# A change to a kernel

A Trainium2 kernel in Tile. Each change is traced through the code before it is run; then its result is given, and at the end why.

## The inputs

From the reference program:

~~~python
D_MODEL = 1024
BATCH = 1
SEQ = 256
DEPTH = 2
D_MIX = D_MODEL
HEAD_DIM = 64
A_HEADS = 6
A_DIM = A_HEADS * HEAD_DIM
IDX_HEADS = 4
IDX_DIM = 64
TOPK_MAX = 256
Q_BLOCK = 128
B_HEADS = 6
B_DK = 64
B_DV = 64
B_DIM = B_HEADS * B_DV
HGRN_CHUNK = 64
C_GROUPS = 4
C_DIM = D_MIX - A_DIM - B_DIM
C_GROUP_DIM = C_DIM // C_GROUPS
C_CHUNK = 128
ROPE_THETA = 10000.0
F_DENSE = 2816
N_EXPERTS = 8
TOP_K = 2
F_EXPERT = 3584
N_DENSE = (DEPTH + 1) // 2
N_MOE = DEPTH // 2
EPS = 1e-6
IN_WIDTHS = (A_DIM, HEAD_DIM, HEAD_DIM, IDX_HEADS * IDX_DIM, IDX_DIM, IDX_HEADS, B_HEADS * B_DK, B_HEADS * B_DK, B_HEADS * B_DV, B_HEADS * B_DV, 2 * C_DIM)
IN_DIM = sum(IN_WIDTHS)
kernel_name = "hybrid_dsa_hgrn2_gmlp_moe_block"
_drawn_inputs = setup_inputs
def setup_inputs(seed: int = 0) -> dict:
    key = jax.random.key(seed)
    ks = jax.random.split(key, 24)
    nrm = lambda k, shape, s: jax.random.normal(k, shape, jnp.float32) * s
    x = nrm(ks[0], (BATCH, SEQ, D_MODEL), 1.0)
    c = nrm(ks[1], (BATCH, D_MODEL), 1.0)
    offsets = jax.random.randint(ks[2], (BATCH, 1), 0, 4096, dtype=jnp.int32)
    positions = offsets + jnp.arange(SEQ, dtype=jnp.int32)[None, :]
    return {
        "x": x,
        "c": c,
        "positions": positions,
        "w_ada": nrm(ks[3], (DEPTH, D_MODEL, 6 * D_MODEL), 0.5 * D_MODEL ** -0.5),
        "b_ada": nrm(ks[4], (DEPTH, 6 * D_MODEL), 0.02),
        "g_norm_mix": 1.0 + nrm(ks[5], (DEPTH, D_MODEL), 0.02),
        "g_norm_ffn": 1.0 + nrm(ks[6], (DEPTH, D_MODEL), 0.02),
        "w_in": nrm(ks[7], (DEPTH, D_MODEL, IN_DIM), D_MODEL ** -0.5),
        "w_out": nrm(ks[8], (DEPTH, D_MIX, D_MODEL), D_MIX ** -0.5),
        "hgrn_lb_logits": nrm(ks[9], (DEPTH, B_HEADS * B_DK), 0.5),
        "hgrn_out_norm": 1.0 + nrm(ks[10], (DEPTH, B_DV), 0.02),
        "gmlp_vnorm_g": 1.0 + nrm(ks[11], (DEPTH, C_DIM), 0.02),
        "gmlp_vnorm_b": nrm(ks[12], (DEPTH, C_DIM), 0.02),
        "gmlp_w_s": nrm(ks[13], (DEPTH, C_GROUPS, C_CHUNK, C_CHUNK), C_CHUNK ** -0.5),
        "gmlp_b_s": 1.0 + nrm(ks[14], (DEPTH, C_GROUPS, C_CHUNK), 0.02),
        "ffn_w_gate": nrm(ks[15], (N_DENSE, D_MODEL, F_DENSE), D_MODEL ** -0.5),
        "ffn_w_up": nrm(ks[16], (N_DENSE, D_MODEL, F_DENSE), D_MODEL ** -0.5),
        "ffn_w_down": nrm(ks[17], (N_DENSE, F_DENSE, D_MODEL), F_DENSE ** -0.5),
        "moe_w_router": nrm(ks[18], (N_MOE, D_MODEL, N_EXPERTS), D_MODEL ** -0.5),
        "moe_w_gate": nrm(ks[19], (N_MOE, N_EXPERTS, D_MODEL, F_EXPERT), D_MODEL ** -0.5),
        "moe_w_up": nrm(ks[20], (N_MOE, N_EXPERTS, D_MODEL, F_EXPERT), D_MODEL ** -0.5),
        "moe_w_down": nrm(ks[21], (N_MOE, N_EXPERTS, F_EXPERT, D_MODEL), F_EXPERT ** -0.5),
        "g_final": 1.0 + nrm(ks[22], (D_MODEL,), 0.02),
    }
def setup_inputs(seed=0):
    import zlib
    import numpy as np
    out = dict(_drawn_inputs(seed))
    spreads = {}
    factors = {'g_norm_mix': 3.318,
     'g_norm_ffn': 3.084,
     'hgrn_out_norm': 7.275,
     'gmlp_vnorm_g': 8.0,
     'gmlp_vnorm_b': 23.982,
     'gmlp_b_s': 8.0,
     'g_final': 8.046}
    for name, (base, spread) in spreads.items():
        noise = np.random.default_rng([zlib.crc32(name.encode()), seed]).standard_normal(out[name].shape)
        drawn = base * np.exp(spread * noise) if base else spread * noise
        out[name] = __import__('jax').numpy.asarray(drawn.astype(out[name].dtype))
    for name, factor in factors.items():
        out[name] = (out[name] * factor).astype(out[name].dtype)
    return out
~~~

## The kernel

This version passes the check below. Parts that the changes do not touch are left out, as marked.

~~~python
import math
from contextlib import ExitStack
import concourse.bass as bass
import concourse.tile as tile
from concourse import mybir
from concourse._compat import with_exitstack
F32 = mybir.dt.float32
F32R = mybir.dt.float32r
BF16 = mybir.dt.bfloat16
I32 = mybir.dt.int32
U32 = mybir.dt.uint32
AF = mybir.ActivationFunctionType
OP = mybir.AluOpType
AX = mybir.AxisListType
PSUM = bass.MemoryType.PSUM
P = 128
S = 256
D = 1024
KC = D // P
NL = 2
F_DENSE = 2816
F_EXP = 3584
NE = 8
# ... lines 24 to 29 left out
GROUPS = "bf bg bq iq tb aq cu cv".split()
C_ID, C_TRI, C_ONE, C_IOTA = (P * i for i in range(4))
C_MEAN = 4 * P
C_I8 = C_MEAN + 1
C_HALF = C_I8 + NE
C_FRQ = C_HALF + 1
C_SGN = C_FRQ + 1
C_W = C_SGN + 1
F_SW32, F_SW64, F_INV, F_TRIL = (P * i for i in range(4))
F_RST = 4 * P
F_BLK = F_RST + S
F_W = F_BLK + 2
NEG = -1.0e30
ORDER = ["bf bg bq iq ada ada tb ada aq cu cv ada", "bf iq bq tb aq cu bg cv"]
# ... lines 44 to 51 stand in the diff
TWO_PI_A = 6.28125
TWO_PI_B = 0.0019350051879882812
TWO_PI_C = 2.0 * math.pi - TWO_PI_A - TWO_PI_B
@with_exitstack
def trunk(ctx: ExitStack, tc: tile.TileContext, I, out):
    nc = tc.nc
    V, A, G, T = nc.vector, nc.scalar, nc.gpsimd, nc.tensor
    base = ctx.enter_context(tc.tile_pool(name="base", bufs=1))
# ... lines 60 to 67 stand in the diff
    ps = ctx.enter_context(tc.tile_pool(name="ps", bufs=1, space=PSUM))
    def ph(name, w=512):
        return ps.tile([P, 512], F32, tag="ph", name=name, bufs=2)[:, :w]
    def pt(name, w=512):
        return ps.tile([P, 512], F32, tag="pt", name=name, bufs=2)[:, :w]
    def pb(name, w=512):
        return ps.tile([P, 512], F32, tag="pb", name=name, bufs=3)[:, :w]
    def pc(name, w=512):
        return ps.tile([P, 512], F32, tag="pc", name=name, bufs=1)[:, :w]
    late1 = hold.tile([P, 4096], F32, tag="late1", name="late1")
    late2 = hold.tile([P, 4096], F32, tag="late2", name="late2")
    def three(t, i, n=3):
        return t[:, i * S:(i + n) * S].rearrange("p (a s) -> p a s", a=n)
    qz_ = late1[:, :6 * S].rearrange("p (a e s) -> p a e s", a=3, e=2)
    hx_ = [three(late1, 6), three(late1, 9)]
    hb_ = three(late1, 12)
    cos_ = late1[:, 15 * S:]
    R_ = three(late2, 0, 6)
    lg_ = three(late2, 6, 6)
    vb_ = late2[:, 12 * S:15 * S].rearrange("p (t c) -> p t c", t=2)
    kB_ = late2[:, 15 * S:]
    def load_raw(src, name, cuts=1):
        n = 1
        for s in src.shape[1:]:
            n *= s
        t = rawp.tile([P, 4096], F32, tag="raw", name=name)
        v = t[:, :n]
        if len(src.shape) == 3:
            src = src.rearrange("p k n -> p (k n)")
        n //= cuts
        for i in range(cuts):
            nc.sync.dma_start(v[:, i * n:(i + 1) * n], src[:, i * n:(i + 1) * n])
        return v
    def late(ins):
        tc.keep_in_program_order(ins)
    def split(v, name, pin=False):
        n = v.shape[1]
        hi = wp.tile([P, 1024], F32R, tag="whi", name="h_" + name)[:, :n]
        lo = wp.tile([P, 1024], F32R, tag="wlo", name="l_" + name)[:, :n]
        A.copy(hi, v)
        x = V.tensor_tensor(lo, v, hi.bitcast(F32), op=OP.subtract)
        if pin:
            late(x)
        return hi, lo
    def mm3(o, a, b, first, last):
        T.matmul(o, a[0], b[0], start=first, stop=False)
        T.matmul(o, a[1], b[0], start=False, stop=False)
        T.matmul(o, a[0], b[1], start=False, stop=last)
    condb = fbase.tile([P, D], F32, name="condb")
    nc.sync.dma_start(condb, I["c"].to_broadcast([P, D]))
    bada = fbase.tile([P, NL, 48], F32, name="bada")
    A.dma_start(bada, I["b_ada"])
    gn = base.tile([P, 2 * NL + 1, KC], F32, name="gn")
    A.dma_start(gn, I["gn"])
    cst = base.tile([P, C_W], F32, name="cst")
    G.dma_start(cst, I["cst"])
    csf = fbase.tile([P, F_W], F32, name="csf")
    xT = base.tile([P, KC, S], F32, name="xT")
    A.dma_start(xT, I["xT"])
    posi = fp.tile([P, S], I32, tag="rz", name="posi", bufs=2)
    G.dma_start(posi, I["pos"].to_broadcast([P, S]))
    lbl = fbase.tile([P, NL, 3], F32, name="lbl")
    G.dma_start(lbl, I["lbl"])
    lmask = fbase.tile([P, len(FINE), 64], I32, name="lmask")
    gv = fbase.tile([P, NL, 2, 2], F32, name="gv")
    onorm = fbase.tile([P, NL], F32, name="onorm")
    wr = fbase.tile([P, KC, NE], F32, name="wr")
# ... lines 135 to 143 stand in the diff
    A.activation(condb, condb, AF.Silu)
    mods = [[(base if l else fbase).tile([P, KC], F32, name=f"mod{l}_{i}") for i in range(6)] for l in range(NL)]
    def ada(l, j):
        w = load_raw(I["w_ada"][l, j], f"ada{l}_{j}", 4 if l == 0 and j < 4 else 1)
        i, c = j // 2, 4 * (j % 2)
        m = mods[l][i]
        for q in range(4):
            sc = w[:, q * D:(q + 1) * D]
            V.tensor_tensor_reduce(sc, sc, condb, scale=1.0, scalar=0.0,
                                   op0=OP.mult, op1=OP.add, accum_out=m[:, c + q:c + q + 1])
        V.tensor_tensor(m[:, c:c + 4], m[:, c:c + 4], bada[:, l, 4 * j:4 * j + 4], op=OP.add)
    def ada_steps(l, j):
        w = load_raw(I["w_ada"][l, j], f"ada{l}_{j}")
# ... lines 157 to 159 left out
        for q in range(4):
            sc = w[:, q * D:(q + 1) * D]
            x = V.tensor_tensor_reduce(sc, sc, condb, scale=1.0, scalar=0.0,
                                       op0=OP.mult, op1=OP.add, accum_out=m[:, c + q:c + q + 1])
            late(x)
            if q < 3:
                yield
        V.tensor_tensor(m[:, c:c + 4], m[:, c:c + 4], bada[:, l, 4 * j:4 * j + 4], op=OP.add)
    def mod(l, i):
        return mods[l][i]
    class Norm:
        def __init__(self, name, bank=pc, tmp=None, direct=False):
            self.name, self.n, self.bank, self.route, self.direct = name, 0, bank, None, direct
            self.tmp = tmp or (lambda k: sml.tile([P, S], F32, tag="sq", name=f"sq{name}{k}", bufs=2))
        def mean(self, v, first, last):
            for t in range(2):
                T.matmul(self.acc[:, t:t + 1], v[:, t * P:(t + 1) * P], cst[:, C_MEAN:C_MEAN + 1],
                         start=first and t == 0, stop=last, skip_group_check=True)
        def square(self, k):
            first, last = self.n == 0, self.n == KC - 1
            if first:
                self.acc = self.bank("ms" + self.name)
            if first and not self.direct:
                s_ = self.sum = sml.tile([P, S], F32, tag="sqs", name="sqs" + self.name, bufs=1)
            else:
                s_ = self.tmp(k)
            A.activation(s_, xT[:, k], AF.Square)
            if self.direct:
                self.mean(s_, first, last)
            elif not first:
                V.tensor_tensor(self.sum, self.sum, s_, op=OP.add)
            if self.route is not None:
                for t in range(2):
                    T.matmul(self.acc[:, 8 + 8 * t:16 + 8 * t], xT[:, k, t * P:(t + 1) * P], self.route[:, k],
                             start=first and t == 0, stop=last, skip_group_check=True)
            if last and not self.direct:
                self.mean(self.sum, self.route is None, True)
            self.n += 1
        def rsqrt(self):
            return rsqrt(self.acc[:, 0:2], 2, self.name)
        def factor(self):
            y = self.rsqrt()
            rb = pb("rb" + self.name, S)
            for t in range(2):
                T.matmul(rb[:, t * P:(t + 1) * P], y[:, t:t + 1].to_broadcast([P, P]), ident, start=True, stop=True)
            return rb
    def norm_mod(norm, gain, sc, sh, name):
        rb = norm.factor()
        tc.no_sync_barrier()
        am = sml.tile([P, KC], F32, tag="am", name="am" + name)
        V.scalar_tensor_tensor(am, sc, 1.0, gain, op0=OP.add, op1=OP.mult)
        both = hold.tile([P, 2, KC, S], F32R, tag="hold", name="h" + name)
        hi, lo = both[:, 0], both[:, 1]
# ... lines 213 to 222 left out
        ang = sml.tile([P, S], F32, tag="sq", name="ang", bufs=2)
        n = sml.tile([P, S], F32, tag="sq", name="angn", bufs=2)
# ... lines 225 to 227 left out
        V.tensor_scalar(n, n, MAGIC, None, op0=OP.subtract)
# ... lines 229 to 233 left out
        A.activation(ct, ang, AF.Sin, scale=0.5)
        V.tensor_tensor(ct, ct, ct, op=OP.mult)
# ... lines 236 to 256 left out
    chosen, gated = set(), set()
    def tick(n=1):
        for _ in range(n):
# ... lines 260 to 267 left out
    early = {}
    def first_piece(w, ncol, name):
        early[name] = split(w[:, :D // ncol * ncol], f"{name}0")
    def pieces(w, ncol, name):
        kk = D // ncol
        for k in range(KC):
            if k % kk == 0:
                if k:
                    tick()
                piece = early.pop(name, None) or split(w[:, k * ncol:min(k + kk, KC) * ncol], f"{name}{k}")
            yield tuple(x[:, (k % kk) * ncol:(k % kk + 1) * ncol] for x in piece)
        tick()
    def proj_feat(w, h, ncol, name, put, late=False):
        bk = [pb(f"{name}p{c}") for c in range((ncol + S - 1) // S)]
        os = [bk[c // 2][:, (c % 2) * S:(c % 2) * S + S] for c in range(ncol // P)]
        rounds = (((0, 0), (1, 0)), ((0, 1),)) if late else (((0, 0), (1, 0), (0, 1)),)
        wks = pieces(w, ncol, name)
        for n, ij in enumerate(rounds):
# ... lines 286 to 290 left out
            for k, wk in enumerate(wks):
                for c, o in enumerate(os):
                    x, y = tuple(x[:, c * P:(c + 1) * P] for x in wk), (h[0][:, k], h[1][:, k])
                    for i, j in ij:
                        T.matmul(o, x[i], y[j], start=k + i + j + c % 2 == 0, stop=k == KC - 1 and j == 1,
                                 skip_group_check=True)
        for c, o in enumerate(os):
            put(c, o)
    def proj_tok(w, h, ncol, name, put):
        os = [pb(f"{name}p{t}", ncol) for t in range(2)]
# ... lines 301 to 327 left out
        for g2 in range(2):
# ... lines 329 to 340 left out
    def hgrn(l, qz, kkT, lf, at, vtok, sg, done):
# ... lines 342 to 357 left out
        V.tensor_tensor(bk, b, bk, op=OP.subtract)
# ... lines 359 to 422 left out
        for hp in range(3):
            o = bk[hp // 2][:, (hp % 2) * S:(hp % 2) * S + S]
            for e in range(2):
                rows = slice(64 * e, 64 * e + 64)
# ... lines 427 to 431 left out
            sq = sml.tile([P, S], F32, tag="sq", name=f"hsq{l}_{hp}", bufs=2)
# ... lines 433 to 438 left out
            rb = ph(f"hr{l}_{hp}", S)
# ... lines 440 to 446 left out
    def topk(l, R, kB, iws, bias):
        scores = {}
        for t in (1, 0):
# ... lines 450 to 452 left out
            for e in range(2):
                o = pt(f"ix{l}_{t}{e}").rearrange("p (a s) -> p a s", a=2)[:, :, :n]
                rows = slice(64 * e, 64 * e + 64)
# ... lines 456 to 459 left out
            sc = bias[t][:, :n]
# ... lines 461 to 475 left out
        def close(t):
            sc = scores[t]
# ... lines 478 to 488 left out
    def attend(l, t, R, kB, vtok, bias, oa):
# ... lines 490 to 499 left out
        sm = sml.tile([P, 6], F32, tag="sm", name=f"sm{l}_{t}")
        for e in range(2):
            hs = slice(3 * e, 3 * e + 3)
            rows = slice(64 * e, 64 * e + 64)
# ... lines 504 to 526 left out
        for e in range(2):
            rows = slice(64 * e, 64 * e + 64)
# ... lines 529 to 542 left out
    def mixers(l, h, adas, norm, nxt):
# ... lines 544 to 558 left out
        sg = fp.tile([P, 3, S], F32, tag="sg", name=f"sg{l}")
# ... lines 560 to 562 left out
        at = fp.tile([P, 2, 6, P], F32, tag="at", name=f"at{l}")
# ... lines 564 to 568 left out
        bias = [fp.tile([P, S], F32, tag="score", name=f"sc{l}_{t}", bufs=2) for t in range(2)]
# ... lines 570 to 596 left out
        def put_q(c, o):
            for e in range(2):
                rows = slice(64 * e, 64 * e + 64)
# ... lines 600 to 636 left out
        rest = [(j, ada_steps(l, j)) for j in adas]
# ... lines 638 to 642 left out
        def parts(ks, src, tags):
# ... lines 644 to 683 left out
    def accumulate(l, acc, mix, w, k):
# ... lines 685 to 689 left out
        for m in range(KC):
            o = acc[m % 4][:, (m // 4) * S:(m // 4) * S + S]
            sl = slice(m * P, m * P + P)
# ... lines 693 to 695 left out
    def add_gated(k, o, gate):
        V.scalar_tensor_tensor(xT[:, k], o, gate[:, k:k + 1], xT[:, k], op0=OP.mult, op1=OP.add)
# ... lines 698 to 702 left out
    def dense_ffn(h, gate, adas, norm, nxt):
        acc = [(ph, ph, pt, pt)[i](f"fa{i}") for i in range(4)]
        nf = F_DENSE // P
        def up(f):
# ... lines 707 to 728 left out
            ah = fp.tile([P, S], F32R, tag="score", name=f"fah{f}", bufs=2)
            al = sml.tile([P, S], F32R, tag="sq", name=f"fal{f}", bufs=2)
# ... lines 731 to 733 left out
        def down(f, w, ah, al):
            dn = split(w[:, 2 * D:3 * D], f"f{f}_2")
            for m in range(KC):
                o = acc[m % 4][:, (m // 4) * S:(m // 4) * S + S]
                sl = slice(m * P, m * P + P)
                first = f == 0 and m < 4
                T.matmul(o, dn[0][:, sl], ah, start=first, stop=False, skip_group_check=True)
                T.matmul(o, dn[1][:, sl], ah, start=False, stop=False, skip_group_check=True)
                T.matmul(o, dn[0][:, sl], al, start=False, stop=f == nf - 1, skip_group_check=True)
        prev = None
        na = len(adas)
        for f in range(nf):
# ... lines 746 to 748 left out
            prev = cur
# ... lines 750 to 752 left out
        down(nf - 1, *prev)
        for m in range(KC):
            add_gated(m, acc[m % 4][:, (m // 4) * S:(m // 4) * S + S], gate)
            norm.square(m)
    rt = {}
    def to_tokens(k):
        f, q = divmod(k, 4)
# ... lines 760 to 762 left out
        if q == 0:
            for t in range(2):
                rt["tok"][f, t] = ((ph, pt), (pt, pb))[f][t](f"ht{t}{f}")
        v = rt["v"][k // 6][:, k % 6]
        A.activation(v, xT[:, k], AF.Copy, scale=rt["am"][:, k:k + 1])
        for t in range(2):
            T.transpose(rt["tok"][f, t][:, q * P:(q + 1) * P], v[:, t * P:(t + 1) * P], ident)
    def warm(n, v):
        for _ in range(n):
            late(T.matmul(rt["idle"], ident, v, start=True, stop=True))
    def first_moe(norm):
        am = rt["am"] = base.tile([P, KC], F32, name="amr")
        V.scalar_tensor_tensor(am, mod(1, 4), 1.0, gn[:, 3], op0=OP.add, op1=OP.mult)
        o = pt("rsh", NE)
        v = fbase.tile([P, KC, NE], F32, name="rshk")
        V.tensor_tensor(v, wr, mod(1, 3).unsqueeze(2).to_broadcast([P, KC, NE]), op=OP.mult)
        u = fbase.tile([P, NE], F32, name="rshs")
        V.tensor_reduce(u, v.rearrange("p k e -> p e k"), axis=AX.X, op=OP.add)
        T.matmul(o, ones, u, start=True, stop=True)
        sh = rt["shift"] = base.tile([P, NE], F32, name="rshift")
        V.tensor_copy(sh, o)
# ... lines 784 to 805 stand in the diff
            for i in range(cuts):
                nc.sync.dma_start(t[:, i * n:(i + 1) * n], src[:, i * n:(i + 1) * n])
            return t
        weights = {}
        last = [(NE - 1, NB - 1, n) for n in "gud"] + [(NE - 1, NB - 2, "d")]
        def block(e, fb, n):
            if (e, fb, n) in weights:
                return weights.pop((e, fb, n))
# ... lines 814 to 822 stand in the diff
        lgs = mp.tile([P, 2, NE], F32, name="lgs")
        for t in range(2):
# ... lines 825 to 834 stand in the diff
        m8 = mp.tile([P, 2, 8], F32, name="rm8")
        ix = mp.tile([P, 2, 8], U32, name="rix")
        ixf = mp.tile([P, 2, 2], F32, name="rixf")
        wt = mp.tile([P, 2, 2], F32, name="rwt")
        oh = mp.tile([P, 2, NE], F32, name="roh")
        both = mp.tile([P, 2, NE], F32, name="rboth")
        i8 = cst[:, C_I8:C_I8 + NE]
        for t in range(2):
            V.max(m8[:, t], lgs[:, t])
            V.max_index(ix[:, t], m8[:, t], lgs[:, t])
        V.tensor_copy(ixf, ix[:, :, 0:2])
        i8b = i8.unsqueeze(1).to_broadcast([P, 2, NE])
        V.tensor_tensor(mask, i8b, ixf[:, :, 0:1].to_broadcast([P, 2, NE]), op=OP.is_equal)
        V.tensor_tensor(oh, i8b, ixf[:, :, 1:2].to_broadcast([P, 2, NE]), op=OP.is_equal)
        V.tensor_tensor(both, mask, oh, op=OP.add)
        pos = pc("pos", 2 * NE).rearrange("p (t e) -> p t e", t=2)
        tri = cst[:, C_TRI:C_TRI + P]
        T.matmul(pos[:, 0], tri, both[:, 0], start=True, stop=True)
        T.matmul(pos[:, 1], tri, both[:, 1], start=True, stop=False)
# ... lines 854 to 871 stand in the diff
        most = mp.tile([P, 1], F32, name="most")
        mosti = mp.tile([P, 1], I32, name="mosti")
        def gates():
            V.tensor_scalar(wt[:, :, 0], wt[:, :, 1], 1.0, None, op0=OP.add)
            V.reciprocal(wt[:, :, 0], wt[:, :, 0])
            V.tensor_tensor(wt[:, :, 1], wt[:, :, 1], wt[:, :, 0], op=OP.mult)
            for t in range(2):
                V.tensor_scalar(gate[:, t], mask[:, t], wt[:, t, 0:1], None, op0=OP.mult)
                V.scalar_tensor_tensor(gate[:, t], oh[:, t], wt[:, t, 1:2], gate[:, t], op0=OP.mult, op1=OP.add)
            n = pb("counts", NE)
            T.matmul(n, ones, both[:, 0], start=True, stop=False)
# ... lines 883 to 982 stand in the diff
        todo = []
        prev = None
# ... lines 985 to 1068 stand in the diff
    for k in range(KC):
        norm.square(k)
    for j in range(4):
        ada(0, j)
    for i, n in enumerate(ORDER[0].split()[:2]):
        g = GROUPS.index(n)
        win[0, g] = load_raw(I[f"w_in{g}"][0], f"win0_{g}", 4 if i == 0 else 1)
    for t, n in ((csf, "csf"), (lmask, "lmask"), (gv, "gv"), (onorm, "onorm"), (wr, "wr")):
        nc.sync.dma_start(t, I[n])
    for l in range(NL):
        h = norm_mod(norm, gn[:, l], mod(l, 1), mod(l, 0), f"m{l}")
        norm = Norm(f"f{l}", ph)
        mixers(l, h, list(range(4, 10)) if l == 0 else list(range(ADA1, 12)), norm,
               (lambda: [w_ffn(f) for f in range(2)]) if l == 0 else ahead_moe)
        if l == 0:
            h = norm_mod(norm, gn[:, 2 + l], mod(l, 4), mod(l, 3), f"f{l}")
            norm = Norm("m1", direct=True)
            dense_ffn(h, mod(l, 5), [(0, 10), (0, 11)] + [(1, j) for j in range(ADA1)], norm, lambda: ahead(1))
    front.close()
    moe(norm)
def constants():
# ... lines 1090 to 1094 left out
    c[:, C_MEAN] = 1.0 / D
# ... lines 1096 to 1098 left out
    c[:, C_I8:C_I8 + NE] = np.arange(NE)
# ... lines 1100 to 1112 left out
        same = i[:, None] // (2 * w) == t[None] // (2 * w)
        m[:, li] = same & (i[:, None] % (2 * w) < w)
    return c, f, m
def layout(x, c, positions, w_ada, b_ada, g_norm_mix, g_norm_ffn, w_in, w_out, hgrn_lb_logits, hgrn_out_norm,
# ... lines 1117 to 1122 left out
    a["xT"] = ac(x[0].T.reshape(KC, P, S).transpose(1, 0, 2))
    a["c"] = ac(c)
    a["pos"] = ac(positions.reshape(1, S))
    a["w_ada"] = ac(w_ada.reshape(NL, D, 12, 4, P).transpose(0, 2, 4, 3, 1).reshape(NL, 12, P, 4 * D))
    a["b_ada"] = ac(b_ada.reshape(NL, 48, P).transpose(2, 0, 1))
    g = np.concatenate([g_norm_mix, g_norm_ffn, g_final[None]])
    a["gn"] = ac(g.reshape(2 * NL + 1, KC, P).transpose(2, 0, 1))
    a["lbl"] = ac(hgrn_lb_logits.reshape(NL, 3, P).transpose(2, 0, 1))
# ... lines 1131 to 1134 left out
    for i, gr in enumerate(groups):
        w = np.concatenate(gr, 2)
        a[f"w_in{i}"] = ac(w.reshape(NL, KC, P, -1).transpose(0, 2, 1, 3))
    w = w_out.reshape(NL, KC, P, D)[:, [3, 4, 5, 6, 7, 0, 1, 2]]
    a["w_out"] = ac(w.reshape(NL, 2, 4, P, D).transpose(0, 1, 3, 2, 4).reshape(NL, 2, P, 4096))
    a["gv"] = ac(np.stack([gmlp_vnorm_g, gmlp_vnorm_b], 1).reshape(NL, 2, 2, P).transpose(3, 0, 1, 2))
    a["gbs"] = ac(gmlp_b_s.reshape(NL, 4, 1, P))
    a["gw"] = ac(gmlp_w_s.transpose(0, 3, 1, 2))
    nf = F_DENSE // P
    fg, fu = (w[0].reshape(KC, P, nf, P).transpose(2, 1, 0, 3).reshape(nf, P, D) for w in (ffn_w_gate, ffn_w_up))
    a["ffn"] = ac(np.concatenate([fg, fu, ffn_w_down[0].reshape(nf, P, D)], 2))
    a["wr"] = ac(moe_w_router[0].reshape(KC, P, NE).transpose(1, 0, 2))
    nb = F_EXP // 512
    for n, w in (("mg", moe_w_gate), ("mu", moe_w_up)):
        a[n] = ac(w[0].reshape(NE, KC, P, nb, 512).transpose(0, 3, 2, 1, 4))
    a["md"] = ac(moe_w_down[0].reshape(NE, nb, 4, P, D).transpose(0, 1, 3, 2, 4))
    return a
def kernel(**inputs):
    import numpy as _np
    import concourse.bacc as _bacc
# ... lines 1155 to 1166 stand in the diff
~~~

## The check

Each version is built for the chip and then run in the instruction-level simulator with its race detector on. The run must end, and the outputs must be finite and agree with the reference within bounds. A version can fail by a data race, a semaphore race, a deadlock, NaN or inf, wrong values, a read of memory that it has not written, or a refusal by the build. The simulator fills memory that was never written with NaN and refuses most reads of bytes that still belong to an earlier tile. Tile gives a tile its slot at its first write; tiles of one tag take their slots in the order in which the code first writes them, while other ready work may be reordered; a deadlock over slots is found when the kernel is built.

## Change 1, to the kernel above

~~~diff
--- before.py
+++ after.py
@@ -44,8 +44,8 @@
 AHEAD = 3
 ADA1 = 11
 PRIORITY = {"hgrn": 60}
-SPARE = (7, 15)
-CYCLE = "raw hold late1 raw raw late2 raw".split()
+CYCLE = "raw hold late1 raw raw late2 raw sp0 sp1 sp2".split()
+CAP = 96
 NEXT = 4
 SENT = -3.0e38
 MAGIC = 12582912.0
@@ -60,8 +60,8 @@
     rawp = ctx.enter_context(tc.tile_pool(name="rawp", bufs=4))
     hold = ctx.enter_context(tc.tile_pool(name="hold", bufs=1))
     tiny = ctx.enter_context(tc.tile_pool(name="tiny", bufs=2))
-    wp = ctx.enter_context(tc.tile_pool(name="wp", bufs=4))
     front = ctx.enter_context(ExitStack())
+    wp = front.enter_context(tc.tile_pool(name="wp", bufs=4))
     fbase = front.enter_context(tc.tile_pool(name="fbase", bufs=1))
     fp = front.enter_context(tc.tile_pool(name="fp", bufs=1))
     sml = front.enter_context(tc.tile_pool(name="sml", bufs=2))
@@ -135,9 +135,9 @@
     ident = cst[:, C_ID:C_ID + P]
     ones = cst[:, C_ONE:C_ONE + P]
     iota = cst[:, C_IOTA:C_IOTA + P]
-    def rsqrt(x, n, name):
-        a = tiny.tile([P, n], F32, tag=f"rs_a{n}", name="rsa" + name)
-        y = tiny.tile([P, n], F32, tag=f"rs_y{n}", name="rsy" + name)
+    def rsqrt(x, n, name, pool=tiny):
+        a = pool.tile([P, n], F32, tag=f"rs_a{n}", name="rsa" + name)
+        y = pool.tile([P, n], F32, tag=f"rs_y{n}", name="rsy" + name)
         V.tensor_scalar(a, x, EPS, None, op0=OP.add)
         G.tensor_tensor(y, a, cst[:, C_HALF:C_HALF + 1].to_broadcast([P, n]), op=OP.pow)
         return y
@@ -784,22 +784,17 @@
         norm.route = sml.tile([P, KC, NE], F32, name="rw", bufs=1)
         V.tensor_tensor(norm.route, wr, am.unsqueeze(2).to_broadcast([P, KC, NE]), op=OP.mult)
     def ahead_moe():
-        w = load_raw(I["mg"][0, 0], "mg0_0")
-        early["w"] = w
-        early["g0_0_0"] = split(w[:, :1024], "g0_0_0")
+        early["w"] = load_raw(I["mg"][0, 0], "mg0_0")
     def moe(norm):
         NB = F_EXP // 512
         mst = ctx.enter_context(ExitStack())
         mp = mst.enter_context(tc.tile_pool(name="mp", bufs=1, reuse_waits="tile"))
         loads = []
         def load(src, name, cuts=1):
-            n = len(loads)
+            tag = CYCLE[len(loads) % len(CYCLE)]
             loads.append(name)
-            if n in SPARE:
-                t = mp.tile([P, 4096], F32, tag="spare", name=name)
-            else:
-                tag = CYCLE[(n - sum(x < n for x in SPARE)) % len(CYCLE)]
-                t = (rawp if tag == "raw" else hold).tile([P, 4096], F32, tag=tag, name=name)
+            pool = rawp if tag == "raw" else mp if tag[:2] == "sp" else hold
+            t = pool.tile([P, 4096], F32, tag=tag, name=name)
             if len(src.shape) == 3:
                 src = src.rearrange("p k n -> p (k n)")
             n = 4096 // cuts
@@ -814,9 +809,8 @@
             return load(I["m" + n][e, fb], f"m{n}{e}_{fb}", 4 if (e, fb, n) in last else 1)
         weights[0, 0, "g"] = early.pop("w")
         loads.append("mg0_0")
-        for x in "u0 g1 u1 d0 g2 u2 d1".split():
+        for x in "u0 g1 u1 d0 g2 u2 d1 g3 u3".split():
             weights[0, int(x[1]), x[0]] = block(0, int(x[1]), x[0])
-        perm = {}
         rt["idle"] = pb("idle", P)
         warm(WARM, norm.sum[:, :P])
         y = norm.rsqrt()
@@ -825,10 +819,10 @@
             V.scalar_tensor_tensor(lgs[:, t], norm.acc[:, 8 + 8 * t:16 + 8 * t], y[:, t:t + 1], rt["shift"],
                                    op0=OP.mult, op1=OP.add)
         tc.no_sync_barrier()
-        def select(e, first, name):
-            s = mp.tile([P, 2, P], F32R, tag="sel", name="sel" + name)
+        def select(at, e, n, name):
+            s = mp.tile([P, 2, P], F32, tag="sel", name="sel" + name, bufs=2)[:, :, :n]
             for t in range(2):
-                V.tensor_scalar(s[:, t], iota, float(first), posm[:, t, e:e + 1], op0=OP.add, op1=OP.is_equal)
+                V.tensor_scalar(s[:, t], iota[:, :n], at[:, t, e:e + 1], None, op0=OP.is_equal)
             return s
         mask = mp.tile([P, 2, NE], F32, name="mask")
         gate = mp.tile([P, 2, NE], F32, name="gate")
@@ -854,18 +848,17 @@
         T.matmul(pos[:, 1], ones, both[:, 0], start=False, stop=True)
         posm = mp.tile([P, 2, NE], F32, name="posm")
         V.tensor_scalar(posm, both, -4096.0, 4096.0, op0=OP.mult, op1=OP.add)
-        hth = mp.tile([P, 2, D], F32R, name="hth")
-        htl = mp.tile([P, 2, D], F32R, name="htl")
+        ht = mp.tile([P, 2, D], F32, name="ht")
         for f in range(2):
             for t in range(2):
                 o, sl = rt["tok"][f, t], slice(512 * f, 512 * f + 512)
-                A.activation(hth[:, t, sl], o, AF.Copy, scale=y[:, t:t + 1])
-                x = V.scalar_tensor_tensor(htl[:, t, sl], o, y[:, t:t + 1], hth[:, t, sl].bitcast(F32),
-                                           op0=OP.mult, op1=OP.subtract)
-                late(x)
+                if f == 0 or t == 0:
+                    A.activation(ht[:, t, sl], o, AF.Copy, scale=y[:, t:t + 1])
+                else:
+                    V.tensor_scalar(ht[:, t, sl], o, y[:, t:t + 1], None, op0=OP.mult)
             if f == 0:
                 V.tensor_tensor(posm, posm, pos[:, 0:2], op=OP.add)
-                first = select(0, 0, "e0")
+                first = select(posm, 0, CAP, "e0")
         V.tensor_tensor(wt[:, :, 1], m8[:, :, 1], m8[:, :, 0], op=OP.subtract)
         A.activation(wt[:, :, 1], wt[:, :, 1], AF.Exp)
         A.preload_act_table_set("silu_and_others")
@@ -883,100 +876,151 @@
             T.matmul(n, ones, both[:, 1], start=False, stop=True)
             V.tensor_reduce(most, n, axis=AX.X, op=OP.max)
             V.tensor_copy(mosti, most)
+        g5m = mp.tile([P, 512], F32, name="g5m")
+        g5x = mp.tile([P, S], F32, name="g5x")
+        grow = mp.tile([P, D], F32, name="grow")
+        xtok = mp.tile([P, 2, D], F32, name="xtok")
+        def rows(o, col, n, w):
+            k = 0
+            for j in range(n):
+                ps_ = slice(j * P // n, (j + 1) * P // n)
+                for i in range(w // P):
+                    T.matmul(o[ps_, i * P:(i + 1) * P], col[:, k:k + 1].to_broadcast([P, P // n]), ident,
+                             start=True, stop=True, skip_group_check=True)
+                    k += 1
+        def row_steps():
+            def gated():
+                o = pc("g5")
+                rows(o, mod(1, 5), 2, 512)
+                A.copy(g5m, o)
+                o = pb("g5x", S)
+                rows(o, mod(1, 5), 4, S)
+                V.tensor_copy(g5x, o)
+            def final(f):
+                o = pc(f"gf{f}")
+                rows(o, gn[:, 4, 4 * f:4 * f + 4], 1, 512)
+                A.copy(grow[:, f * 512:f * 512 + 512], o)
+            def tokens(t):
+                for f in range(2):
+                    o = (pc, pb)[f](f"xt{t}{f}")
+                    for q in range(4):
+                        T.transpose(o[:, q * P:(q + 1) * P], xT[:, 4 * f + q, t * P:(t + 1) * P], ident)
+                    (A.copy, V.tensor_copy)[f](xtok[:, t, f * 512:f * 512 + 512], o)
+            return [gated, lambda: tokens(0), lambda: tokens(1), lambda: final(0), lambda: final(1)]
         def gather4(s, f, name, bank=pc):
-            o = bank(f"ga{name}_{f}")
+            n = s.shape[2]
+            o = bank(f"ga{name}_{f}", 4 * n)
             for q in range(4):
-                k, n = 4 * f + q, 0
+                k = 4 * f + q
                 for t in range(2):
-                    for part in (hth, htl):
-                        T.matmul(o[:, q * P:(q + 1) * P], part[:, t, k * P:(k + 1) * P], s[:, t],
-                                 start=n == 0, stop=n == 3)
-                        n += 1
+                    T.matmul(o[:, q * n:(q + 1) * n], ht[:, t, k * P:(k + 1) * P], s[:, t], start=t == 0, stop=t == 1)
             return o.rearrange("p (k s) -> p k s", k=4)
-        def slot_gate(s, e, name):
-            o = pc("sg" + name, 1)
+        def gated_sel(at, e, n, first, name):
+            s = mp.tile([P, 2, P], F32, tag="selg", name="selg" + name, bufs=2)
+            r = P // n
+            i = iota[:, first:first + n]
+            if r > 1:
+                i = i.unsqueeze(1).to_broadcast([P, r, n])
             for t in range(2):
-                T.matmul(o, s[:, t].bitcast(F32), gate[:, t, e:e + 1], start=t == 0, stop=t == 1)
-            g = mp.tile([P, 1], F32, tag="sgate" + name[0], name="sgs" + name, bufs=4)
-            V.tensor_copy(g, o)
+                v = s[:, t].rearrange("p (r n) -> p r n", r=r) if r > 1 else s[:, t]
+                V.tensor_scalar(v, i, at[:, t, e:e + 1], gate[:, t, e:e + 1], op0=OP.is_equal, op1=OP.mult)
+            return s
+        def scatter_mat(ss, name):
+            o = pc("sm" + name, len(ss) * S)
+            for i, s in enumerate(ss):
+                for t in range(2):
+                    T.transpose(o[:, i * S + t * P:i * S + (t + 1) * P], s[:, t], ident)
+            g = mp.tile([P, 2, S], F32, tag="scat", name="scat" + name)[:, :len(ss)]
+            A.copy(g.rearrange("p a s -> p (a s)"), o)
             return g
-        def scatter_mat(s, name):
-            o = pc("sm" + name, S)
-            for t in range(2):
-                T.transpose(o[:, t * P:(t + 1) * P], s[:, t].bitcast(F32), ident)
-            g = (mp.tile([P, S], F32R, tag="scat", name="scat" + name) if name[0] == "e" else
-                 mp.tile([P, 512], F32R, tag="atl", name="scat" + name, bufs=2)[:, :S])
-            A.copy(g, o)
-            return g
-        def scatter2(y, g, f, name, bank=pc, norm=None):
-            o = bank(f"sc{name}_{f}")
-            for i in range(2):
-                m = 2 * f + i
-                for n in range(2):
-                    T.matmul(o[:, i * S:(i + 1) * S], y[:, n, m * P:(m + 1) * P], g, start=n == 0, stop=n == 1)
-            for i in range(2):
-                add_gated(2 * f + i, o[:, i * S:(i + 1) * S], mod(1, 5))
-                if norm:
-                    norm.square(2 * f + i)
+        def add_tok(t, f, o):
+            x = xtok[:, t, f * 512:f * 512 + 512]
+            V.tensor_tensor(x, x, o, op=OP.add)
+        def scatter(ys, g, t, name):
+            ym, yx = ys
+            os = [(pc, pb)[f](f"sc{name}{t}{f}") for f in range(2)]
+            ts = slice(t * P, t * P + P)
+            for f in range(2):
+                r = slice(64 * f, 64 * f + 64)
+                T.matmul(os[f], g[r, 0, ts], ym[r], start=True, stop=False, skip_group_check=True)
+            for n, j in enumerate((0, 2, 1, 3)):
+                r = slice(32 * j, 32 * j + 32)
+                T.matmul(os[j // 2][:, (j % 2) * S:(j % 2) * S + S], g[r, 1, ts], yx[r],
+                         start=False, stop=n > 1, skip_group_check=True)
+            for f in range(2):
+                add_tok(t, f, os[f])
         sels, hgs = {}, {}
         def gather_steps(e):
             def start():
-                sels[e] = select(e, 0, f"e{e}") if e else first
-                if e % 2:
-                    if not perm:
-                        perm["t"] = mp.tile([P, 4096], F32R, tag="spare", name="perm")
-                    hgs[e] = tuple(perm["t"][:, i:i + 1024].rearrange("p (k s) -> p k s", k=KC) for i in (2048, 3072))
-                else:
-                    hgs[e] = (mp.tile([P, KC, P], F32R, tag="hgh", name=f"hgh{e}"),
-                              mp.tile([P, KC, P], F32R, tag="hgl", name=f"hgl{e}"))
+                sels[e] = select(posm, e, CAP, f"e{e}") if e else first
+                hgs[e] = mp.tile([P, KC, CAP], F32, tag="hg", name=f"hg{e}", bufs=2)
             def half(f):
                 o = gather4(sels[e], f, f"e{e}", pc if e else pb)
                 for q in range(4):
                     k = 4 * f + q
                     sh = mod(1, 3)[:, k:k + 1]
-                    A.activation(hgs[e][0][:, k], o[:, q], AF.Identity, bias=sh)
-                    V.scalar_tensor_tensor(hgs[e][1][:, k], o[:, q], sh, hgs[e][0][:, k].bitcast(F32),
-                                           op0=OP.add, op1=OP.subtract)
+                    if q % 2:
+                        V.tensor_scalar(hgs[e][:, k], o[:, q], sh, None, op0=OP.add)
+                    else:
+                        A.activation(hgs[e][:, k], o[:, q], AF.Identity, bias=sh)
             return [start, lambda: half(0), lambda: half(1)]
+        def half(w, hg, name, bank):
+            o = bank("p" + name, S)
+            for k in range(KC):
+                for j in range(2):
+                    T.matmul(o[64 * j:64 * j + 64], hg[:, k, :64], w[:, k * 512 + j * S:k * 512 + j * S + S],
+                             start=k == 0, stop=k == KC - 1, skip_group_check=True)
+            return o
+        def rest(wg, wu, hg, name):
+            o = ph("r" + name, S)
+            for k in range(KC):
+                for j in range(4):
+                    w = (wu, wg)[j // 2]
+                    c = k * 512 + (j % 2) * S
+                    T.matmul(o[32 * j:32 * j + 32], hg[:, k, 64:CAP], w[:, c:c + S],
+                             start=k == 0, stop=k == KC - 1, skip_group_check=True)
+            return o
         def act(pg, pu, name):
-            a = mp.tile([P, 512], F32, tag="mact", name="a" + name, bufs=1)
+            a = mp.tile([P, S], F32, tag="mact", name="a" + name, bufs=2)
             A.activation(a, pg, AF.Silu)
             V.tensor_tensor(a, a, pu, op=OP.mult)
             return a
-        def half(w, hg, name, bank):
-            o = bank("p" + name)
-            for k in range(KC):
-                if k % 2 == 0:
-                    piece = early.pop(f"{name}_{k}", None) or split(w[:, k * 512:(k + 2) * 512], f"{name}_{k}")
-                hi, lo = (x[:, (k % 2) * 512:(k % 2) * 512 + 512] for x in piece)
-                mm3(o, (hg[0][:, k], hg[1][:, k]), (hi, lo), k == 0, k == KC - 1)
-            return o
-        def act_t(a, name):
-            o = pb("t" + name)
-            for c in range(4):
+        def act_rest(o, name):
+            a = mp.tile([P, S], F32, tag="ract", name="ar" + name, bufs=2)[:64]
+            A.activation(a, o[64:], AF.Silu)
+            V.tensor_tensor(a, a, o[:64], op=OP.mult)
+            return a
+        def act_t(a, ar, name):
+            o = pt("t" + name, 384)
+            for c in range(2):
                 T.transpose(o[:, c * P:(c + 1) * P], a[:, c * P:(c + 1) * P], ident)
-            ah = mp.tile([P, 512], F32R, tag="ath", name="ath" + name, bufs=2)
-            al = mp.tile([P, 512], F32R, tag="atl", name="atl" + name, bufs=2)
-            A.copy(ah, o)
-            V.tensor_tensor(al, o, ah.bitcast(F32), op=OP.subtract)
-            return ah, al
-        def down(e, fb, at, dn):
+            for c in range(2):
+                T.transpose(o[:, S + c * 64:S + c * 64 + 64], ar[:, c * P:(c + 1) * P], ident[:64, :64])
+            at = mp.tile([P, 384], F32, tag="at", name="at" + name, bufs=2)
+            A.copy(at, o)
+            return at
+        def down(e, fb, at, dn, dx):
             w = block(e, fb, "d")
-            for c in range(4):
-                hi, lo = split(w[:, c * D:(c + 1) * D], f"d{e}_{fb}_{c}")
-                sl = slice(c * P, c * P + P)
-                for f in range(2):
-                    ws = slice(f * 512, f * 512 + 512)
-                    mm3(dn[f], (at[0][:, sl], at[1][:, sl]), (hi[:, ws], lo[:, ws]),
-                        fb == 0 and c == 0, fb == NB - 1 and c == 3)
-        def finish(dn, g, name):
-            y = perm["t"][:, :2048].rearrange("p (a d) -> p a d", a=2)
-            for f in range(2):
-                sl = slice(f * 512, f * 512 + 512)
-                A.activation(y[:, 0, sl], dn[f], AF.Copy, scale=g)
-                V.scalar_tensor_tensor(y[:, 1, sl], dn[f], g, y[:, 0, sl].bitcast(F32),
-                                       op0=OP.mult, op1=OP.subtract)
-            return y
+            for part in range(2):
+                for i in range(4):
+                    j, c = divmod(i, 2)
+                    first, end = fb == 0 and i == 0, fb == NB - 1 and i == 3
+                    if part == 0:
+                        for f in range(2):
+                            T.matmul(dn[64 * f:64 * f + 64], at[:, c * P + j * 64:c * P + j * 64 + 64],
+                                     w[:, i * D + f * 512:i * D + f * 512 + 512], start=first, stop=end,
+                                     skip_group_check=True)
+                    else:
+                        for q in range(4):
+                            T.matmul(dx[32 * q:32 * q + 32], at[:, S + c * 64 + j * 32:S + c * 64 + j * 32 + 32],
+                                     w[:, i * D + q * S:i * D + q * S + S], start=first, stop=end,
+                                     skip_group_check=True)
+        def finish(dn, dx, name):
+            ym = mp.tile([P, 512], F32, tag="ym", name="ym" + name)
+            yx = mp.tile([P, S], F32, tag="yx", name="yx" + name)
+            V.tensor_tensor(ym, dn, g5m, op=OP.mult)
+            V.tensor_tensor(yx, dx, g5x, op=OP.mult)
+            return ym, yx
         for step in gather_steps(0):
             with tc.high_priority(offset=100):
                 step()
@@ -985,84 +1029,103 @@
         for b in range(NE * NB + 1):
             e, fb = divmod(b, NB)
             if b < NE * NB:
+                if b == 1:
+                    todo += row_steps()
                 if fb == NEXT and e + 1 < NE:
                     todo += gather_steps(e + 1)
                 if fb == 0:
                     hg = hgs[e]
-                    if e:
-                        sg = slot_gate(sels[e], e, f"e{e}")
-                pg = half(block(e, fb, "g"), hg, f"g{e}_{fb}", ph)
+                wg = block(e, fb, "g")
+                pg = half(wg, hg, f"g{e}_{fb}", ph)
             if prev:
-                at = act_t(prev[2], f"{prev[0]}_{prev[1]}")
+                at = act_t(prev[2], prev[3], f"{prev[0]}_{prev[1]}")
             if b < NE * NB:
-                pu = half(block(e, fb, "u"), hg, f"u{e}_{fb}", pt)
+                wu = block(e, fb, "u")
+                pu = half(wu, hg, f"u{e}_{fb}", pt)
                 a = act(pg, pu, f"{e}_{fb}")
+                ar = act_rest(rest(wg, wu, hg, f"{e}_{fb}"), f"{e}_{fb}")
                 if not b:
                     gates()
-                    sg = slot_gate(sels[e], e, f"e{e}")
             if prev:
                 if fb == NEXT:
-                    sm = scatter_mat(sels[e], f"e{e}")
+                    sm = scatter_mat([gated_sel(posm, e, 64, 0, f"m{e}"), gated_sel(posm, e, 32, 64, f"x{e}")], f"e{e}")
                 if prev[1] == 0:
-                    dn = [pb(f"dn{prev[0]}_{f}") for f in range(2)]
-                down(prev[0], prev[1], at, dn)
+                    dn, dx = pb(f"dn{prev[0]}"), pb(f"dx{prev[0]}", S)
+                down(prev[0], prev[1], at, dn, dx)
                 if prev[1] == NB - 1 and prev[0] < NE - 1:
-                    y = finish(dn, prev[3], f"e{prev[0]}")
-                    todo = [lambda f=f, y=y, sm=sm, n=prev[0]: scatter2(y, sm, f, f"e{n}")
-                            for f in range(4)] + todo
+                    y = finish(dn, dx, f"e{prev[0]}")
+                    todo = [lambda t=t, y=y, sm=sm, n=prev[0]: scatter(y, sm, t, f"e{n}") for t in range(2)] + todo
             if todo:
                 todo.pop(0)()
             if b < NE * NB:
-                prev = (e, fb, a, sg)
+                prev = (e, fb, a, ar)
         rv = nc.values_load(mosti[0:1, 0:1], min_val=0, max_val=S)
-        with tc.If(rv > P):
-            overflow(select, gather4, slot_gate, scatter_mat, scatter2, act, finish, mp)
-        y = finish(dn, prev[3], f"e{NE - 1}")
-        sq = rawp.tile([P, 4096], F32, tag="raw", name="sqfin")
-        norm = Norm("fin", pb, lambda k: sq[:, k * S:(k + 1) * S], True)
-        for f in range(4):
-            scatter2(y, sm, f, f"e{NE - 1}", (ph, pt)[f % 2], norm)
-        rb = norm.factor()
+        with tc.If(rv > CAP):
+            overflow(CAP, select, gather4, gated_sel, scatter_mat, add_tok, rows, posm, mp)
+        with tc.If(rv > CAP + P):
+            overflow(CAP + P, select, gather4, gated_sel, scatter_mat, add_tok, rows, posm, mp)
+        y = finish(dn, dx, f"e{NE - 1}")
+        ss = mp.tile([P, 2], F32, name="ss")
         fo = rawp.tile([P, 4096], F32, tag="raw", name="fo")
-        for k in range(KC):
-            o = fo[:, k * S:(k + 1) * S]
-            V.scalar_tensor_tensor(o, xT[:, k], gn[:, 4, k:k + 1], rb, op0=OP.mult, op1=OP.mult)
-            nc.sync.dma_start(out[:, k], o)
+        for t in range(2):
+            scatter(y, sm, t, f"e{NE - 1}")
+            x, o = xtok[:, t], fo[:, t * D:(t + 1) * D]
+            A.activation(o, x, AF.Square, scale=1.0 / 32, accum_out=ss[:, t:t + 1])
+            r = rsqrt(ss[:, t:t + 1], 1, f"fin{t}", mp)
+            for f in range(2):
+                sl = slice(f * 512, f * 512 + 512)
+                V.scalar_tensor_tensor(o[:, sl], x[:, sl], r, grow[:, sl], op0=OP.mult, op1=OP.mult)
+                nc.sync.dma_start(out[t, :, sl], o[:, sl])
         mst.close()
-    def overflow(select, gather4, slot_gate, scatter_mat, scatter2, act, finish, mp):
+    def overflow(first, select, gather4, gated_sel, scatter_mat, add_tok, rows, posm, mp):
+        pm = mp.tile([P, 2, NE], F32, tag="pmo", name=f"pmo{first}")
+        room = mp.tile([P, 4096], F32, tag="sp0", name=f"room{first}")
+        V.tensor_scalar(pm, posm, float(-first), None, op0=OP.add)
+        g5, hg, y = (room[:, i * D:(i + 1) * D] for i in range(3))
+        hg = hg.rearrange("p (k s) -> p k s", k=KC)
+        a, at = (room[:, 3 * D + i * 512:3 * D + i * 512 + 512] for i in range(2))
+        for f in range(2):
+            o = ph(f"g5o{first}_{f}")
+            rows(o, mod(1, 5)[:, 4 * f:4 * f + 4], 1, 512)
+            A.copy(g5[:, f * 512:f * 512 + 512], o)
         for e in range(NE):
-            s = select(e, P, f"o{e}")
-            hg = mp.tile([P, KC, P], F32, tag="hgh", name=f"ohg{e}")
+            n = f"o{first}_{e}"
+            s = select(pm, e, P, n)
             for f in range(2):
-                o = gather4(s, f, f"o{e}")
+                o = gather4(s, f, n)
                 for q in range(4):
                     k = 4 * f + q
                     A.activation(hg[:, k], o[:, q], AF.Identity, bias=mod(1, 3)[:, k:k + 1])
-            g, sm = slot_gate(s, e, f"o{e}"), scatter_mat(s, f"o{e}")
-            dn = [bank(f"odn{e}") for bank in (ph, pt)]
+            sm = scatter_mat([gated_sel(pm, e, P, 0, n)], n)
+            dn = [bank("dn" + n) for bank in (ph, pt)]
             for fb in range(F_EXP // 512):
-                name = f"o{e}_{fb}"
+                name = f"{n}_{fb}"
                 v = []
-                for n, src, bank in (("g", I["mg"], ph), ("u", I["mu"], pt)):
-                    w = load_raw(src[e, fb], f"m{n}{name}")
-                    o = bank(f"p{n}{name}")
+                for m, src, bank in (("g", I["mg"], ph), ("u", I["mu"], pt)):
+                    w = load_raw(src[e, fb], f"m{m}{name}")
+                    o = bank(f"p{m}{name}")
                     for k in range(KC):
                         T.matmul(o, hg[:, k], w[:, k * 512:(k + 1) * 512], start=k == 0, stop=k == KC - 1)
                     v.append(o)
-                a = act(v[0], v[1], name)
+                A.activation(a, v[0], AF.Silu)
+                V.tensor_tensor(a, a, v[1], op=OP.mult)
                 o = pc("t" + name)
                 for c in range(4):
                     T.transpose(o[:, c * P:(c + 1) * P], a[:, c * P:(c + 1) * P], ident)
-                at = mp.tile([P, 512], F32, tag="ath", name="ath" + name, bufs=2)
                 A.copy(at, o)
                 w = load_raw(I["md"][e, fb], f"md{name}")
                 for c in range(4):
                     for f in range(2):
                         T.matmul(dn[f], at[:, c * P:(c + 1) * P], w[:, c * D + f * 512:c * D + f * 512 + 512],
                                  start=fb == 0 and c == 0, stop=fb == F_EXP // 512 - 1 and c == 3)
-            y = finish(dn, g, f"o{e}")
-            for f in range(4):
-                scatter2(y, sm, f, f"o{e}")
+            for f in range(2):
+                sl = slice(f * 512, f * 512 + 512)
+                V.tensor_tensor(y[:, sl], dn[f], g5[:, sl], op=OP.mult)
+            for t in range(2):
+                for f in range(2):
+                    o = pc(f"sc{n}{t}{f}")
+                    T.matmul(o, sm[:, 0, t * P:(t + 1) * P], y[:, f * 512:f * 512 + 512], start=True, stop=True)
+                    add_tok(t, f, o)
     ropet["t"] = rope_tables()
     lower_bounds()
     norm = Norm("m0")
@@ -1155,12 +1218,12 @@
     import concourse.tile as _tile
     from concourse.bass_utils import run_bass_kernel_spmd as _run
     arrays = layout(**{k: _np.asarray(v) for k, v in inputs.items()})
-    nc = _bacc.Bacc("TRN2", target_bir_lowering=False, num_devices=1)
+    nc = _bacc.Bacc("TRN2", target_bir_lowering=False, num_devices=1, dynamic_dma_scratch_size=4096)
     args = {k: nc.dram_tensor(f"in_{k}_dram", v.shape, mybir.dt.from_np(v.dtype), kind="ExternalInput").ap()
             for k, v in arrays.items()}
-    out = nc.dram_tensor("out_0_dram", (P, KC, S), F32, kind="ExternalOutput").ap()
+    out = nc.dram_tensor("out_0_dram", (2, P, D), F32, kind="ExternalOutput").ap()
     with _tile.TileContext(nc, schedule_with_timeline_sim=True) as tc:
         trunk(tc, args, out)
     r = _run(nc, [{f"in_{k}_dram": v for k, v in arrays.items()}], core_ids=[0])
     o = r.results[0]["out_0_dram"]
-    return _np.ascontiguousarray(o.transpose(2, 1, 0)).reshape(1, S, D)
+    return _np.ascontiguousarray(o).reshape(1, S, D)
~~~

### Trace

1. The diff, hunk by hunk.
 - Constants: `CYCLE` gains `sp0 sp1 sp2`, `SPARE` goes, and `CAP = 96` arrives.
 - Pools: `wp` moves from the outer stack into `front`.
 - `rsqrt` takes a `pool`.
 - `ahead_moe` keeps only the raw load. `load` picks among rawp, hold and mp tags, and two more blocks are preloaded.
 - `select` becomes F32 with a width `n`. `ht` replaces `hth/htl`.
 - New `g5m, g5x, grow, xtok`, `rows`, `row_steps`. New `gated_sel` and `scatter`, a rewritten `scatter_mat`, and a single `hg` tile (bufs=2). `half`, `rest`, `down` now pack PSUM by partition halves or quadrants.
 - Main loop: `todo += row_steps()` at b == 1, `dn, dx` in `pb`, and a scatter of two steps.
 - Tail: two overflow branches and a token-major output.
 - `overflow` is rewritten on `room` (tag sp0).
 - `kernel`: DMA scratch 4096, output shape (2, P, D).

2. `wp` in `front`. Does the MoE part still call `split`? `ahead_moe` drops it, and the new `half` and `down` feed `w[:, ...]` directly. No printed user remains after `front.close()`. Closed.

3. Load ring. `loads` begins as `["mg0_0"]`, so the nine preloads take indices 1..9: u0 hold, g1 late1, u1 raw, d0 raw, g2 late2, u2 raw, d1 sp0, g3 sp1, u3 sp2. Index 10 is d2 on raw, taking the slot of g0, which is consumed at b = 0. The consumption order g0 u0 g1 u1 d0 g2 u2 d1 g3 u3 d2 matches the load order, so no slot is wanted before its holder has a reader. Closed.

4. Space, in bytes per partition.
 - rawp 4 × 16384 = 65536. hold 3 × 16384 = 49152.
 - Printed base tiles kept into MoE: xT 8192, cst 524 × 4 = 2096, gn 160, mods 192, amr and rshift 64, about 10704. tiny is a few hundred.
 - mp: sp 49152, ht 8192, sel 2048, selg 2048, scat 2048, g5m 2048, g5x 1024, grow 4096, xtok 8192, hg 2 × 8 × 96 × 4 = 6144, mact 2048, ract 2048, at 3072, ym 2048, yx 1024, small tiles about 800. Sum about 96030.
 - The total is about 221700. The Trainium skill's SBUF page gives 224 KiB = 229376 active, less the DMA scratch. With 4096 in place of 16384, 225280 remains. It fits by about 3.5 KB on the printed tiles.

5. PSUM slots. Tags: ph 2, pt 2, pb 3, pc 1, together 8 banks. In a steady trip `pg` and `rest` use ph, and `pu` and `act_t` use pt. `dn, dx` hold two pb slots and the third serves `g5x`, `xt`, or the scatter's second bank. Could the pb scatter at b = 8 wait on `dn, dx` of the next expert? Those are two, and the scatter is the third. No cycle.

6. Accumulation flags. `half` writes `o[64 * j:64 * j + 64]`, and `rest` and `dx` write 32-partition quadrants. Each region gets `start` at its own first matmul. The Trainium skill's PSUM page says a starting matmul clears the bits of the whole bank for the quadrants it writes, so groups in different quadrants do not clear each other. In `scatter` one full-height start covers each bank, then 256-column halves accumulate. In `gather4` each q finishes t = 0, 1 before the next start. Closed.

7. Operand legality. `act_rest` reads PSUM partitions 64 up and 0..63, one PSUM input per instruction. `finish` reads PSUM with one SBUF tensor. The scatter's operands `g[r, 1, ts]` and `yx[r]` both start at 32·j, so their row tiles match. GpSimd `pow` in `rsqrt` uses SBUF only. No fault.

8. Row layout. `rows(o, mod(1,5), 2, 512)` fills partitions 0..63 with features 0..511 and the rest with 512..1023, which is how `dn[64 * f:...]` is laid out. `g5x` does the same by four quadrants of 256. Consistent.

9. Work list. One step is taken per trip by `if todo: todo.pop(0)()`. `row_steps` returns five: gated, tokens0, tokens1, final0, final1. `gather_steps(e)` returns three: start, half0, half1. NB = 3584 // 512 = 7, NEXT = 4. Is expert 1's gather done before b = 7? Trips by hand:
 - b = 0: list empty.
 - b = 1: five steps added, gated runs, four left.
 - b = 2: tokens0 runs. b = 3: tokens1 runs. Left: final0, final1.
 - b = 4: fb == NEXT, so start, half0, half1 are appended. The list is final0, final1, start, half0, half1; final0 runs.
 - b = 5: final1 runs.
 - b = 6: start runs. It makes `hgs[1] = mp.tile(... tag="hg" ...)` and the selection. Left: half0, half1.
 - b = 7: e = 1, fb = 0, `hg = hgs[e]`, and the key exists. Then `pg = half(wg, hg, ...)` issues matmuls with `hg[:, k, :64]`.

10. Who writes `hg1` before that? Its only writers are `A.activation(hgs[e][:, k], ...)` and `V.tensor_scalar(hgs[e][:, k], ...)` inside half0 and half1, still in the list. At the end of b = 7, `todo = [scatter t0, scatter t1] + todo` puts two more steps ahead, so half0 runs at b = 9 and half1 at b = 10. Meanwhile `half` for g and u, and `rest`, read the tile from b = 7 on. Could the scheduler move the writes earlier? Dependencies follow program order, so the later write becomes a write-after-read behind those matmuls. No other statement pops the list.

11. The nature of the read. `hg` has two buffers. `hg0` is live through expert 0, and `hg1` has no write, hence no slot given by a write, when it is read. Its bytes in mp are either unwritten or still those of a `front` tile. Later experts are safe: for expert 2 the list is empty after b = 10, and b = 11, 12, 13 take start, half0, half1. The old list held only the three gather steps over trips 4, 5, 6, which just fit.

12. Remaining places. The row steps themselves finish by b = 5, before `finish` at b = 7 and before the first `add_tok`. `grow` is read only at the end. In the overflow, `room` lays g5, hg, y, a, at in 3 × 1024 + 2 × 512 = 4096 columns, exactly the tile. Output: `out[t, :, sl]` matches (2, P, D).

13. Weighing. The read of `hg1` before any write is fixed by program order and met on every schedule, at the first block of expert 1. If the read went through, NaN or wrong values would follow, but the unwritten read comes first. The space total is tight but does not exceed the limit on the printed tiles. The forecast is a read of memory never written, or still another tile's.

Verdict before the run: it reads memory that it has not written, or goes out of bounds (chance of passing: 3 in 100).

### Result

The version deadlocked.

~~~text
DeadlockException: Deadlock detected!
Tile scato96_0_12524 (needed by I-12473, BassTileConditionalBlock from kernel.py::1063) is waiting for a slot of tag 'scat' of pool 'mp' (bufs=1); all of that tag's slots are held by scate7_12166.
If the tiles on a line above must be live at the same time, raise bufs= for their tag or give some of them another tag.
  line 1225, in kernel: with _tile.TileContext(nc, schedule_with_timeline_sim=True) as tc:
~~~

## Trying a fix

The message says that scato96_0, made inside the first conditional block, waits for the only slot of 'scat' in 'mp', held by scate7. Expert 7's matrix is made at b = 7 * 7 + 4 = 53 and last read by the final `scatter`, after both `overflow` calls; these want the slot first. The change set this off by dropping the choice of tag in `scatter_mat`, which sent overflow matrices to "atl". Overflow needs 256 columns in a slot free by then: "ract" holds exactly that, its last reader is `act_t` at b = 56, and no space is added. No other tag used in `overflow` is held across it at the printed places. Separately, steps 9 and 10 hold: expert 1's halves trail five row steps, so they go first.

~~~diff
--- before.py
+++ after.py
@@ -931,5 +931,7 @@
                 for t in range(2):
                     T.transpose(o[:, i * S + t * P:i * S + (t + 1) * P], s[:, t], ident)
-            g = mp.tile([P, 2, S], F32, tag="scat", name="scat" + name)[:, :len(ss)]
+            main = name[0] == "e"
+            g = mp.tile([P, len(ss), S], F32, tag="scat" if main else "ract", name="scat" + name,
+                        bufs=1 if main else 2)
             A.copy(g.rearrange("p a s -> p (a s)"), o)
             return g
@@ -1033,5 +1035,5 @@
                     todo += row_steps()
                 if fb == NEXT and e + 1 < NE:
-                    todo += gather_steps(e + 1)
+                    todo = gather_steps(e + 1) + todo
                 if fb == 0:
                     hg = hgs[e]
~~~

Overflow matrices no longer wait for scate7, and "ract" keeps its 1024 bytes per slot. With gathers first, b = 4, 5, 6 run start and both halves, so expert 1 reads a written tile at b = 7; scatters take b = 7 and 8, the final rows b = 9 and 10, and the list is empty at b = 11. Space does not grow. What remains is a fault the deadlock hid, perhaps in the packed PSUM groups or the values. Chance of passing: 77 in 100.

The patched version failed with a data race.

~~~text
PsumBankConflict: PSUM bank conflict (core 0): PE WRITE(sce000_6673) and the earlier PE WRITE(sce000_6673) both use PSUM bank 0, partitions 0-31, and nothing orders them: the earlier instruction is PE instruction #4154 and engine PE is only synchronized with PE instructions through #4149. PSUM collision: two Tensor Engine matmuls from different row tiles (stationary operands at SBUF partitions 0 and 32, tiling mode 32x128) write the same PSUM bank quadrant (partitions 0-127 and 0-127) without ordering. The PE array runs different row tiles of one tiling mode concurrently; on trn2 this is NRT error 1004 (PSUM_COLLISION) at 4 or more fp32 columns per matmul and silently wrong sums at 1-2 columns. Order the two with a semaphore wait, or put them on different banks. (neuron-cc's scheduler fences such pairs, in a pass concourse does not run; Tile serializes the accesses to each PSUM bank.)
[cut]
~~~

### A second try, on top of the first

The deadlock is gone and a fault it hid shows: two TensorE writes of sce000, the f = 0 bank of `scatter` for expert 0, t = 0, with stationary operands at partitions 0 and 32. These are j = 0 and j = 1 of the new loop over `(0, 2, 1, 3)`: `j // 2` sends both to `os[0]`, and 2 and 3 to `os[1]`. Disjoint columns do not help, since each row tile writes all 128 partitions of one bank; Tile adds nothing to queue order. Trace step 7 checked only operand starts. Each bank must have one row tile: the `ym` matmul already uses 64f, so `yx` gets 512 columns, zero outside each quadrant's half, and one 64-row matmul. Its extra 1024 bytes come from "sel", whose tile is read out before the next selection.

~~~diff
--- before.py
+++ after.py
@@ -821,5 +821,5 @@
         tc.no_sync_barrier()
         def select(at, e, n, name):
-            s = mp.tile([P, 2, P], F32, tag="sel", name="sel" + name, bufs=2)[:, :, :n]
+            s = mp.tile([P, 2, P], F32, tag="sel", name="sel" + name, bufs=1)[:, :, :n]
             for t in range(2):
                 V.tensor_scalar(s[:, t], iota[:, :n], at[:, t, e:e + 1], None, op0=OP.is_equal)
@@ -946,8 +946,5 @@
                 r = slice(64 * f, 64 * f + 64)
                 T.matmul(os[f], g[r, 0, ts], ym[r], start=True, stop=False, skip_group_check=True)
-            for n, j in enumerate((0, 2, 1, 3)):
-                r = slice(32 * j, 32 * j + 32)
-                T.matmul(os[j // 2][:, (j % 2) * S:(j % 2) * S + S], g[r, 1, ts], yx[r],
-                         start=False, stop=n > 1, skip_group_check=True)
+                T.matmul(os[f], g[r, 1, ts], yx[r], start=False, stop=True, skip_group_check=True)
             for f in range(2):
                 add_tok(t, f, os[f])
@@ -1020,7 +1017,10 @@
         def finish(dn, dx, name):
             ym = mp.tile([P, 512], F32, tag="ym", name="ym" + name)
-            yx = mp.tile([P, S], F32, tag="yx", name="yx" + name)
+            yx = mp.tile([P, 512], F32, tag="yx", name="yx" + name)
+            V.memset(yx, 0.0)
             V.tensor_tensor(ym, dn, g5m, op=OP.mult)
-            V.tensor_tensor(yx, dx, g5x, op=OP.mult)
+            for j in range(4):
+                r, c = slice(32 * j, 32 * j + 32), (j % 2) * S
+                V.tensor_tensor(yx[r, c:c + S], dx[r], g5x[r], op=OP.mult)
             return ym, yx
         for step in gather_steps(0):
~~~

Bank f now receives only 64-row matmuls from partition 64f, so no second row tile meets it. The zero halves add nothing, and each 256-column part gets its own quadrant's 32 rows. The tile pool's total is unchanged: 1024 bytes more for "yx", 1024 less for "sel". With one "sel" slot every gather ends before the next selection is written, in the overflow too. A further fault or wrong values behind this one is the main risk. Chance of passing: 80 in 100.

The patched version passed the check.

The build gets past the slots and the simulated run ends race-free with outputs in bounds; it was not run on a chip. The patch cures the deadlock and the row-tile collision, giving up the 32-row scatter matmuls and the second "sel" slot. That slot cut and the new gather order were never tested alone. "Each bank must have one row tile" is too strong: the message also allows ordering by a semaphore wait. "Checked only operand starts" is too: step 7 also counted PSUM inputs.

## Why change 1 failed

Tiles of one tag share its `bufs` slots, and a conditional block is scheduled as one unit, so a tile written before the block and read after it keeps its slot throughout it; the message confirms this. The final scatter cannot move ahead of the block: its `pc` tiles follow those of `overflow`, and tiles of one tag are first written in code order. The separate tag for names not beginning with `e` protected the earlier kernel.

The second fault's rule is in the Trainium skill's PSUM page: TensorE writes from different row tiles must not meet in one bank and quadrant, and software must keep them apart. The earlier `scatter2` used full 128-row operands, so it had a single row tile.

On a chip. The build stops while the instructions are being ordered, so no program exists and nothing reaches a chip.

The trace in hindsight. Step 12 visited `overflow` but checked only the columns of `room`; step 5 tested slots for PSUM tags alone, and step 4 counted `scat` as 2048 bytes without asking who holds its one buffer. Listing the callers of `scatter_mat` and the last read of `sm` would have shown two live tiles.

Steps 9 to 11 are sound by recount: at b = 7 `hgs[1]` exists but half0 and half1 are still queued. The patched version runs them at b = 5 and 6. No run reported this fault, since the deadlock came first and the first try already moved the gather; step 13 ranked it first although the build orders slots before any simulated read.

Step 7 closed `scatter` because the two operands of each matmul start on matching partitions. It did not compare the row tiles of successive matmuls that share a bank, which would have shown the collision that the second run reported.

To carry over. When a change merges two tags of a pool into one, list every caller that makes a tile of it and the last read of each; tiles written before a conditional block and read after it must leave enough slots of their tag free for the tiles first written inside. When it splits a matmul by rows, also list the row tiles that write each PSUM bank and quadrant; different ones of one tiling mode need separate banks, or a wait or an explicit drain between them.
